# A change to a kernel

A Trainium2 kernel in raw Bass. Each change is traced through the code before it is run; then its result is given, and at the end why.

## The inputs

From the reference program:

~~~python
D_MODEL = 1024
BATCH = 1
SEQ = 128
DEPTH = 1
DEC_BATCH = 1
DEC_SEQ = 1024
PAST_LEN = 128
GRID_W = 64
D_MIX = D_MODEL
D_HY = D_MIX // 2
D_ML = D_MIX - D_HY
ML_HEADS = 4
ML_HD = D_ML // ML_HEADS
CHUNK = 128
HY_BANDS = 16
HY_EMB = 2 * HY_BANDS + 1
HY_FFN = 64
HY_DECAY_TARGET = 1e-2
HY_FAST_DECAY_PCT = 0.3
HY_SLOW_DECAY_PCT = 1.5
HY_MIN_DECAY = math.log(HY_DECAY_TARGET) / HY_SLOW_DECAY_PCT
HY_MAX_DECAY = math.log(HY_DECAY_TARGET) / HY_FAST_DECAY_PCT
D_FF = 2816
N_GATES = 4 * ML_HEADS
N_IN = 3 * D_HY + 4 * D_ML + N_GATES
N_MOD = 6 * D_MODEL
EPS = 1e-6
F32 = jnp.float32
kernel_name = 'hyena_mlstm_prefix_diffusion_step'
~~~

The reference program's inputs, by name, type and shape:

~~~text
x_prompt: float32 [1, 128, 1024]
x_sample: float32 [1, 1024, 1024]
state_mlstm_C: float32 [1, 1, 2, 4, 128, 128]
state_mlstm_n: float32 [1, 1, 2, 4, 128]
state_mlstm_m: float32 [1, 1, 2, 4]
c: float32 [1, 1024]
c_ctx: float32 [1024]
ada_w: float32 [1, 1024, 6144]
ada_b: float32 [1, 6144]
norm_mix_w: float32 [1, 1024]
w_in: float32 [1, 1024, 3600]
b_gate: float32 [1, 16]
hy_conv_w: float32 [1, 3, 1536]
hy_conv_b: float32 [1, 1536]
hy_filt_w1: float32 [1, 33, 64]
hy_filt_b1: float32 [1, 64]
hy_filt_w2: float32 [1, 64, 64]
hy_filt_b2: float32 [1, 64]
hy_filt_w3: float32 [1, 64, 64]
hy_filt_b3: float32 [1, 64]
hy_filt_w4: float32 [1, 64, 1024]
hy_freq: float32 [1, 64]
hy_bias: float32 [1, 512]
ml_conv_w: float32 [1, 3, 1024]
ml_conv_b: float32 [1, 1024]
ml_norm_w: float32 [1, 512]
w_out: float32 [1, 1024, 1024]
norm_ffn_w: float32 [1, 1024]
ffn_w_up: float32 [1, 1024, 5632]
ffn_conv_w: float32 [1, 3, 3, 5632]
ffn_conv_b: float32 [1, 5632]
ffn_w_down: float32 [1, 2816, 1024]
final_norm_w: float32 [1024]
~~~

## The kernel

This version passes the check below. Parts that the changes do not touch are left out, as marked.

~~~python
import math
from contextlib import ExitStack
import numpy as np
import concourse.bass as bass
from concourse import mybir
F32 = mybir.dt.float32
F32R = mybir.dt.float32r
ALU = mybir.AluOpType
ACT = mybir.ActivationFunctionType
P = 128
D = 1024
KD = D // P
LS, LP = 1024, 128
T = LS + LP
NB, BW = 3, 384
assert NB * BW == T
DH = 512
CH = DH // P
HEADS, HD = 4, 128
DFF = 2816
JF = DFF // P
QOFF, KOFF, VOFF, OOFF, GOFF = 3 * DH, 4 * DH, 5 * DH, 6 * DH, 7 * DH
W_IN_UNITS = [DH, DH + 256, 2 * DH, 2 * DH + 256, 0, 256] + [QOFF + 256 * i for i in range(8)]
EPS = 1e-6
UNIT = 2048
NT = T // P
ROWS = 64
PK = HEADS * NT
# ... lines 29 to 47 left out
def positions(L):
# ... lines 49 to 53 left out
    deltas = np.abs(lin(dmin, dmax, DH))
    decay = np.exp((-t * deltas[None, :]).astype(np.float64)).astype(np.float32)
    return z, decay
def constants():
    zs, ds = positions(LS)
    zp, dp = positions(LP)
    zT = np.zeros((P, DH + LP))
    zT[0:33] = np.concatenate([zs[0:DH], zp], 0).T
    zT[64:97, 0:DH] = zs[DH:].T
# ... lines 63 to 70 left out
    for kt in range(2):
        rows = slice(P * kt, P * kt + P)
        for a in range(2):
            for r in range(4):
                for b in range(2):
                    fwd_units[kt, :, a, r, b, :] = turn[a][r][rows, P * b:P * b + P].T
# ... lines 77 to 81 left out
    prompt = np.stack([c.T, sn.T, c * (2.0 / 256), sn * (2.0 / 256)], 1).reshape(P, 4 * P)
# ... lines 83 to 111 left out
    def load(self, sp, u, src, view=None):
# ... lines 113 to 131 left out
def load_forward(sp, ring, io, u, at=0):
# ... lines 133 to 138 left out
def load_w_out(sp, ring, io, u, at=0):
    ring.load(sp, at + u, io["w_out"][0, :, 256 * u:256 * u + 256].rearrange("(k p) c -> p k c", p=P), lambda r: cols(r, 256))
def weigh_rows(nc, mem, raw, done):
    for h in range(HEADS):
# ... lines 143 to 225 left out
WT = T + GAP
# ... lines 227 to 236 left out
def project_and_hyena(nc, io, mem, dram, x, h_hi, h_lo, stage, first_memory, last_out):
# ... lines 238 to 241 left out
    with Phase(nc, "hyf") as mid:
        vs = mid.sb("v_spectrum", [P, 8, DH // 2])
        cross = mid.sb("cross", [P, 8, DH // 2])
        ks = mid.sb("k_spectrum", [P, 8, DH // 2])
        v_hi = mid.sb("v_hi", [P, NT, DH], F32R)
        v_lo = mid.sb("v_lo", [P, NT, DH], F32R)
        c_hi = mid.sb("c_hi", [P, UNIT // 2], F32R)
        c_lo = mid.sb("c_lo", [P, UNIT // 2], F32R)
    with Phase(nc, "hyi") as late:
        i_hi = late.sb("i_hi", [P, 2, UNIT], F32R)
        i_lo = late.sb("i_lo", [P, 2, UNIT], F32R)
        y_hi = late.sb("y_hi", [P, 2 * DH], F32R)
        y_lo = late.sb("y_lo", [P, 2 * DH], F32R)
        y_raw = late.sb("y_raw", [P, 2 * DH])
        even = late.sb("even", [P, CH, DH])
        conv_p = late.sb("conv_p", [P, DH])
        value = late.sb("value", [P, T])
        x0 = late.sb("x0", [P, 2, T])
# ... lines 260 to 262 left out
    with Phase(nc, "proj") as ph:
# ... lines 264 to 328 left out
        rows_out = ph.sem("scan_rows_out")
# ... lines 330 to 333 left out
        ends, after, starts = chunks[:, 0:2, :], chunks[:, 2, :], chunks[:, 3, :]
        start, end, wc, m0 = (small[:, i:i + 1] for i in range(4))
        DIRS = (slice(0, PK), slice(64, 64 + PK))
        ROWS_OF = (slice(0, HEADS), slice(32, 32 + HEADS))
        def in_time(a, d):
            return a if d == 0 else a[:, ::-1]
        def packed(row):
            return row.rearrange("h (c t) -> (h c) t", t=P)
# ... lines 342 to 436 left out
        def by_two(a):
            return a[:].rearrange("p a c -> p (a c)").rearrange("p (t c) -> p t c", c=DH)
        blk = ph.block()
        @blk.sync
        def _(sp):
# ... lines 442 to 446 left out
            def store(n):
# ... lines 448 to 450 left out
                if k == "tokens":
# ... lines 452 to 456 left out
                    sp.dma_start(dram[name][3 * b:3 * b + 3, :, off:off + 256].rearrange("t p c -> p t c"),
# ... lines 458 to 467 left out
                dst = dram[k][b % CH]
                sp.dma_start(dst[:, 0:LS], src[:, 0:LS]).then_inc(sem, 16)
                sp.dma_start(dst[:, LS:T], src[:, PROMPT]).then_inc(sem, 16)
            def load_spectrum(kt):
                if kt < 0:
                    sp.wait_ge(gated, CH)
                    sp.dma_start(by_two(ks)[:, 0:2], dram["kt_prompt"]).then_inc(k_in, 16)
                else:
                    sp.wait_ge(folded, kt + 1)
                    sp.dma_start(ks[:], dram["kt"][kt]).then_inc(k_in, 16)
            def store_spectrum(kt):
                sp.wait_ge(folded, kt + 2)
                if kt < 0:
                    sp.dma_start(dram["yp"], by_two(vs)[:, 0:2]).then_inc(spectrum_out, 16)
                else:
                    sp.dma_start(dram["ys"][kt], tiles(kt)[0][:]).then_inc(spectrum_out, 16)
# ... lines 484 to 492 left out
            def load_y(g):
                if g == 0:
                    sp.wait_ge(sums_done, 9)
                    sp.wait_ge(spectrum_out, 16)
                    sp.dma_start(y_raw[:].rearrange("p (t c) -> p t c", c=DH), dram["yp"]).then_inc(y_in, 16)
                    return
                sp.wait_ge(spectrum_out, 16 * 5)
                sp.wait_ge(y_lo_done, g)
                p, c = (g - 1) // CH, (g - 1) % CH
                dst = y_raw[:].rearrange("p (k a c) -> p k a c", k=2, a=4)
                for kt in range(2):
                    src = dram["ys"][2 * kt + c // 2]
                    sp.dma_start(dst[:, kt], src[:, 4 * p:4 * p + 4, (c % 2) * P:(c % 2 + 1) * P]).then_inc(y_in, 16)
            def load_block(c):
                if c:
                    sp.wait_ge(finished, c)
                if c >= 2:
                    sp.wait_ge(y_out, 16 * (c - 1))
                for n in (hv_items[c], x0_items[c]):
                    s = count(n, *STORED) - 1
                    sp.wait_ge(stored[s % ST], 32 * (s // ST + 1))
                sp.dma_start(value[:], dram["hv"][c]).then_inc(v_in, 16)
                sp.dma_start(x0[:, c % 2, :], dram["x0"][c]).then_inc(v_in, 16)
            def store_block(c):
                if c >= CH:
                    return
                sp.wait_ge(finished, c + 1)
                sp.dma_start(dram["y"][c], x0[:, c % 2, :]).then_inc(y_out, 16)
            def gate_transfers(n):
                if n == 3:
                    sp.wait_ge(evac, count(2, "gates", "tokens"))
                    for i in range(2):
                        for d in range(2):
                            p0 = 64 * i + 32 * d
                            sp.dma_start(dram["gate_rows"][i, d], mem["gates"][p0:p0 + HEADS, :]).then_inc(gates_out, 16)
                if n == 22:
                    sp.wait_ge(gates_out, 64)
                    sp.wait_ge(rows_clear, 3)
                    for i, dst in enumerate((gi, gf)):
                        for d in range(2):
                            sp.dma_start(dst[DIRS[d], :], packed(dram["gate_rows"][i, d])).then_inc(gates_in, 16)
                    for d in range(2):
                        sp.dma_start(m0[ROWS_OF[d], :], io["state_mlstm_m"][0, 0, d].rearrange("(h o) -> h o", o=1)).then_inc(m0_in, 16)
                if n == 26:
                    sp.wait_ge(gate_max, 1)
                    for d in range(2):
                        last = (P - 1) * (1 - d)
                        for i, src in enumerate((g_max, g_b)):
                            sp.dma_start(dram["chunk_ends"][i, d].rearrange("(p o) -> p o", o=1), src[DIRS[d], last:last + 1])\
                              .then_inc(ends_out, 16)
                    sp.wait_ge(ends_out, 64)
                    for d in range(2):
                        for i in range(2):
                            sp.dma_start(ends[ROWS_OF[d], i, :], dram["chunk_ends"][i, d].rearrange("(h c) -> h c", c=NT))\
                              .then_inc(ends_in, 16)
                if n == 28:
                    sp.wait_ge(starts_made, 1)
                    for d in range(2):
                        sp.dma_start(dram["chunk_starts"][d].rearrange("(h c) -> h c", c=NT), starts[ROWS_OF[d], :])\
                          .then_inc(starts_out, 16)
                    sp.wait_ge(starts_out, 32)
                    for d in range(2):
                        sp.dma_start(start[DIRS[d], :], dram["chunk_starts"][d].rearrange("(p o) -> p o", o=1)).then_inc(starts_in, 16)
                if n == 31:
# ... lines 557 to 563 stand in the diff
                sp.wait_ge(c_lo_done, max(1, h - 1))
                half = slice(UNIT // 2 * ((h - 1) % 2), UNIT // 2 * ((h - 1) % 2) + UNIT // 2)
                sp.dma_start(constant_raw(h), io["k_fwd"][(h - 1) // 4][:, half]).then_inc(c_in[constant_kind(h)], 16)
            for n in range(len(items)):
                u = items[n][2]
                if n in (13, 15):
                    load_constants(5 if n == 13 else 6)
                if n == first_item(u):
                    if u + 2 < len(units):
                        weights_ready(sp, u + 1)
                        c0 = units[u + 2]
                        sp.dma_start(cols(raw(u + 2), 256), io["w_in"][0, :, c0:c0 + 256].rearrange("(k p) c -> p k c", p=P))\
                          .then_inc(loaded, 16)
                if n == 4:
                    sp.dma_start(constant_raw(0), io["k_prompt"]).then_inc(c_in[0], 16)
                if n == 9:
                    load_spectrum(-1)
                if n == 10:
                    load_constants(1)
                    load_constants(2)
                if n in (11, 19):
                    store_spectrum((n - 13) // 2)
                if n == 11:
                    load_spectrum(0)
                if n == 19:
                    load_inverse(0)
                    load_y(0)
                if n in (21, 22):
                    load_inverse(n - 20)
                if 21 <= n <= 28:
                    load_y(n - 20)
                if n == 27:
                    weights_ready(sp, 13)
                    sp.wait_ge(i_lo_done, 3)
                    for i in range(2):
                        sp.dma_start(cols(mem["w_raw"][:, i, :], 256), io["w_out"][0, :, 256 * i:256 * i + 256]
                                     .rearrange("(k p) c -> p k c", p=P)).then_inc(w_out_in, 16)
                if n > 26:
                    store_block(n - 27)
                if 26 <= n < 30:
                    load_block(n - 26)
                gate_transfers(n)
                if kind(n) in STORED:
                    store(n)
                if n in (13, 15, 17):
# ... lines 609 to 615 stand in the diff
            for i in range(ST):
                sp.wait_ge(stored[i], 32 * ((total - i + ST - 1) // ST))
        @blk.gpsimd
        def _(pool):
            nc.gpsimd.memset(gw[:], 0.0).then_inc(gw_zero, 1)
            nc.gpsimd.memset(gb[:], 0.0).then_inc(gw_zero, 1)
            def split_unit_lo(u):
                pool.wait_ge(w_hi_done, u)
                dst = mem["w_lo"][:, split_at(u), :]
                nc.gpsimd.tensor_tensor(dst, raw(u), mem["w_hi"][:, split_at(u), :].bitcast(F32), ALU.subtract)\
                  .then_inc(w_lo_done, 1)
            for n in range(CHUNKS):
                if lo_splitter(n) == "pool":
                    split_chunk_lo(nc.gpsimd, n)
                if n == 18:
                    split_unit_lo(1)
            pool.wait_ge(gw_hi, 1)
            nc.gpsimd.tensor_tensor(gl[:], gw[:], gh[:].bitcast(F32), ALU.subtract).then_inc(gw_lo, 1)
            def split_constants_lo(h):
                pool.wait_ge(c_hi_done, h + 1)
                n = constant_width(h)
                nc.gpsimd.tensor_tensor(c_lo[:, 0:n], constant_raw(h), c_hi[:, 0:n].bitcast(F32), ALU.subtract).then_inc(c_lo_done, 1)
            def constants_between(n, i):
                what, r = part_at(n, i)
                if what == "prompt":
                    split_constants_lo(1)
                if what == "sums" and r < 7:
                    split_constants_lo(r + 2)
            for n in range(len(items)):
                u = items[n][2]
                if n == 10:
                    split_constants_lo(0)
                constants_between(n, 0)
                if n == 21:
                    pool.wait_ge(sums_done, 9)
                    for a in (gi, gf, small):
                        nc.gpsimd.memset(a[:], 0.0).then_inc(rows_clear, 1)
                if kind(n) == "k":
                    pool.wait_ge(silued, count(n, "q", "k"))
                    nc.gpsimd.tensor_scalar(stage_of(n), stage_of(n), HD ** -0.5, 0.0, ALU.mult, ALU.add).then_inc(scaled, 1)
                if n == last_item(u) and u + 2 < len(units):
                    split_unit_lo(u + 2)
                constants_between(n, 2)
            pool.wait_ge(w_out_hi, 1)
            nc.gpsimd.tensor_tensor(mem["w_lo"][:, 1, :], mem["w_raw"][:, 1, :], mem["w_hi"][:, 1, :].bitcast(F32), ALU.subtract)
        @blk.tensor
        def _(pe):
            def norm_chunk(n):
                g, k = n // KD, n % KD
                if n >= 2:
                    pe.wait_ge(full_done, n - 1)
                for i, t in enumerate(GROUPS[g]):
                    last = nc.tensor.transpose(ps[:, 6 + n % 2, i * P:(i + 1) * P], x[:, t, k * P:(k + 1) * P], mem["ident"][:])
                last.then_inc(turned, 1)
            def block_pieces(n, w_hi, w_lo, pieces, chunks):
                out = product_at(n)
                return product(nc, [out[:, a:z] for a, z in pieces], w_hi, w_lo, lambda k, i: h_hi[:, k, pieces[i][0]:pieces[i][1]],
                               lambda k, i: h_lo[:, k, pieces[i][0]:pieces[i][1]], chunks,
                               first=chunks[0] == 0, last=chunks[-1] == KD - 1)
            def weights(n):
# ... lines 676 to 704 left out
            def sums(h):
# ... lines 706 to 718 left out
                on = slice(half * (DH // 2), (half + 1) * (DH // 2))
                for i in range(2):
                    for q in range(2):
                        r = residue(sine, i, q)
                        last = product(nc, [ps[:, 6 + i, q * (DH // 2):(q + 1) * (DH // 2)]], lambda t: ch[:, 2 * r + t, :],
# ... lines 724 to 726 left out
            def transform_back(g):
# ... lines 728 to 736 left out
                if g == 0:
                    yh, yl = (a[:].rearrange("p (t c) -> p t c", c=DH) for a in (y_hi, y_lo))
# ... lines 739 to 792 left out
        def _(act):
# ... lines 794 to 881 left out
            for n in range(len(items)):
# ... lines 883 to 894 left out
                if k == "gates":
                    out = product_at(n)
                    nc.scalar.activation(mem["gates"][:, 0:LS], out[:, 0:LS], ACT.Identity, bias=gb[:, 0:1])
                    nc.scalar.activation(mem["gates"][:, LS:T], out[:, PROMPT], ACT.Identity, bias=gb[:, 0:1]).then_inc(evac, 1)
# ... lines 899 to 922 left out
        def _(dve):
# ... lines 924 to 997 left out
            def finish(c):
# ... lines 999 to 1006 left out
                step.do(stt(out=value[:, LS:T], in0=conv_p[:, c * P:(c + 1) * P], scalar=gain_p, in1=value[:, LS:T],
# ... lines 1008 to 1044 left out
            def gate_parts(n):
# ... lines 1046 to 1051 left out
                if n == 25:
# ... lines 1053 to 1058 left out
                    for d, on in enumerate(DIRS):
# ... lines 1060 to 1062 left out
                    for d, on in enumerate(DIRS):
# ... lines 1064 to 1080 left out
                if n == 29:
# ... lines 1082 to 1085 left out
                    for d, on in enumerate(DIRS):
# ... lines 1087 to 1122 left out
FW = DH + LP
def modulation_and_taps(nc, io, mem, k_hi, k_lo):
# ... lines 1125 to 1128 left out
    with Phase(nc, "filt") as ph:
# ... lines 1130 to 1134 left out
        w4 = ph.sb("w4", [P, 2 * DH])
        w4_pm = ph.sb("w4_pm", [P, 2, DH])
# ... lines 1137 to 1141 left out
        summed = ph.sb("summed", [P, 2, 2, DH])
        largest = ph.sb("largest", [P, DH])
        decay = ph.sb("decay", [P, 2, DH])
        size = ph.sb("size", [P, 2, 2, DH])
        arg, turns = (size[:].rearrange("p a b c -> p (a b c)")[:, i * FW:(i + 1) * FW] for i in range(2))
        absum = ph.sb("absum", [P, 2, DH])
# ... lines 1148 to 1151 left out
        rows_in = ph.sem("rows_in")
# ... lines 1153 to 1206 left out
        def positions_of(j):
            if j == NT - 1:
                return 0, slice(DH, FW)
# ... lines 1210 to 1215 left out
        def _(sp):
# ... lines 1217 to 1228 left out
            for p in range(PARTS):
# ... lines 1230 to 1236 left out
                if p == 2:
                    sp.wait_ge(zeroed, 1)
                    for dst, src in loads:
                        sp.dma_start(dst, src).then_inc(rows_in, 16)
# ... lines 1241 to 1243 left out
        def _(pool):
# ... lines 1245 to 1248 left out
            a, b = w4[:, 0:DH], w4[:, DH:2 * DH]
# ... lines 1250 to 1263 left out
        def _(pe):
# ... lines 1265 to 1301 left out
            for layer in range(1, 3):
                mlp_layer(layer)
                if layer == 2:
                    pe.wait_ge(rows_in, 16 * n_rows)
# ... lines 1306 to 1462 left out
def filter_spectra(nc, io, mem, dram, x_hi, x_lo, norm, stage):
    STEPS4 = [(kt, half) for kt in range(2) for half in range(2)]
    HC2 = DH // 2
    with Phase(nc, "kt") as ph:
# ... lines 1467 to 1479 left out
        prompt = stage[:, 0, 0:2 * DH].rearrange("p (a c) -> p a c", a=2)
# ... lines 1481 to 1487 left out
        def _(sp):
# ... lines 1489 to 1494 left out
            sp.dma_start(dram["kt_prompt"], prompt).then_inc(prompt_out, 16)
            for n in range(4):
                sp.wait_ge(spec_done, n + 1)
                sp.dma_start(dram["kt"][n], spec[:, n % 2]).then_inc(spec_out[n % 2], 16)
# ... lines 1499 to 1538 left out
            ring.split_hi(act, 2)
            for g in range(12):
                n = g // 3
                act.wait_ge(full, g + 2)
                if n and g % 3 == 0:
                    act.wait_ge(spec_done, n)
                if n and g % 3 == 2:
                    act.wait_ge(read, g - 2)
                nc.scalar.activation(low_part(g).rearrange("p a c -> p (a c)"), pair(g)[:, 1, :], ACT.Copy).then_inc(odd, 1)
                if g == 7:
                    ring.split_hi(act, 3)
                if g % 3 == 2:
                    if n >= 2:
                        norm.take_root(act, n - 2)
                    if n >= 1:
                        norm.squares(act, n - 1)
            norm.take_root(act, 2)
        @blk.vector
        def _(dve):
            step = Chain(dve, step_sem)
            tt = nc.vector.tensor_tensor
            dve.wait_ge(full, 1)
            nc.vector.tensor_copy(prompt, pair(2)).then_inc(prompt_read, 1)
            for g in range(12):
                n = g // 3
                bank, low = pair(g)[:, 0, :].rearrange("p (a c) -> p a c", c=HC2), low_part(g)
                dve.wait_ge(odd, g + 1)
                if g % 3 < 2:
                    m = g % 3
                    step.do(tt(parts[:, 4 * m:4 * m + 2, :], bank, low, ALU.add))
                    tt(low[:, m, :], bank[:, m, :], low[:, m, :], ALU.subtract).then_inc(read, 1)
                    continue
                tt(parts[:, 3:7:3, :], bank, low, ALU.subtract).then_inc(read, 1)
                dve.wait_ge(read, g + 1)
                if n >= 2:
                    dve.wait_ge(spec_out[n % 2], 16)
                butterflies(step, tt, spec[:, n % 2], parts)
                dve.sem_inc(spec_done, 1)
                if n >= 2:
                    norm.scale(dve, n - 2)
                if n >= 1:
                    norm.mean(dve, n - 1)
            norm.scale(dve, 2)
G_SRC, G_FLOOR, G_STATE = range(3)
def chunk_units():
    units = [(0, 8, 0, True), (1, 8, 0, True)]
    for j in range(8):
        units += [(0, j, 1, j < 7), (1, 7 - j, 1, j < 7)]
    return units
def phase_mixer(nc, io, mem, dram, x, mean_sq, last_out):
    with Phase(nc, "mlstm") as outer:
        hacc = outer.sb("h", [P, NT, HEADS, HD])
        C = outer.sb("C", [P, 2, 8, HD + 1])
        sum_sq = outer.sb("sum_sq", [P, NT, HEADS])
        parts_in = {c: outer.sem(f"output_parts_in{c}") for c in range(NT)}
        chunk_scan(nc, io, mem, dram, x, hacc, C, sum_sq, parts_in, last_out)
        mixer_output(nc, io, mem, dram, x, hacc, C, sum_sq, parts_in, mean_sq)
def chunk_scan(nc, io, mem, dram, x, hacc, C, sum_sq, parts_in, last_out):
    ps = mem["psum"]
    units = chunk_units()
    N = len(units)
# ... lines 1600 to 1606 stand in the diff
            order.append(un[1])
    first_unit = {c: min(n for n, un in enumerate(units) if un[1] == c) for c in order}
    second_unit = {c: max(n for n, un in enumerate(units) if un[1] == c) for c in order}
    def is_first(n):
        return first_unit[units[n][1]] == n
    def updates_before(n):
        return sum(1 for i in ups if i < n)
    def updates_upto_same(n):
        d, c, s, _ = units[n]
        last = [i for i in ups if i < n and units[i][0] == d and units[i][2] == s]
        return updates_before(last[-1]) + 1 if last else 0
    with Phase(nc, "scan") as ph:
        mask = ph.sb("mask", [P, 2, P])
        col = ph.sb("col", [P, 3, P])
        wcb = ph.sb("wcb", [P, P])
        q, k = x[:, 0:HC, :], x[:, HC:KD, :]
        kn = ph.sb("k_tok", [P, NT, HC, HD])
        v = ph.sb("v", [P, NT, HC, HD + 1])
        c_rows = ph.sb("c_rows", [P, 8, HD])
        n_rows = ph.sb("n_rows", [8, HD])
        spread = ph.sb("rows_spread", [P, RB, 2, HC, P])
        top = ph.sb("top", [P, 2, HC, P])
        dec = ph.sb("decay", [P, 2, HC, P])
        prob = ph.sb("prob", [P, 2, HC, P])
        qw = ph.sb("weighted_q", [P, 2, HC, P])
        wv = ph.sb("weighted_v", [P, 2, HC, E])
        den = ph.sb("den", [P, 2, HC])
        first_exp = ph.sb("first_exp", [P, 1])
        square = ph.sb("square", [P, HC, HD])
        squared = ph.sem("squared")
        w_out_hi = ph.sem("w_out_hi")
        mask_in = ph.sem("mask_in")
        chunk_in = [ph.sem(f"keys_and_queries_in{c}") for c in range(NT)]
        v_in = [ph.sem(f"values_in{c}") for c in range(NT)]
        c_in = ph.sem("state_in")
        cleared = ph.sem("state_cleared")
        ones_set = ph.sem("ones_set")
        col_turned = ph.sem("gate_columns_transposed")
        col_done = ph.sem("gate_columns_copied")
        k_turned = ph.sem("keys_transposed")
        k_copied = ph.sem("keys_copied")
        c_turned = ph.sem("state_transposed")
        c_copied = ph.sem("state_copied")
        rows_in = [ph.sem(f"rows_in{i}") for i in range(RB)]
        score = ph.sem("scores_done")
        top_done = ph.sem("top_done")
        dec_done = ph.sem("decay_done")
        prob_done = ph.sem("prob_done")
        qw_done = ph.sem("weighted_q_done")
        wv_done = ph.sem("weighted_v_done")
        num_done = ph.sem("numerators_done")
        den_done = ph.sem("denominators_done")
        state_mm = ph.sem("state_product_done")
        state_done = ph.sem("state_updated")
        set_done = ph.sem("h_set")
        add_done = ph.sem("h_added")
        step_sem = ph.sem("dve_step")
        B_S, B_N, B_C = 0, 2, 6
        blk = ph.block()
        def heads(bank):
            return ps[:, bank, :].rearrange("p (h d) -> p h d", h=HC)
        def wide(bank, h):
            return ps[:, bank + h // 2, (h % 2) * E:(h % 2) * E + E]
        def at_heads(a, d, c):
            return a[:, 64 * d + c:64 * d + c + 3 * NT + 1:NT]
        def wait_out(eng, n):
            if is_first(n):
                eng.wait_ge(set_done, sum(is_first(i) for i in range(n + 1)))
            else:
                eng.wait_ge(add_done, sum(not is_first(i) for i in range(n + 1)))
        def keys_before(n):
            return sum(1 for c in order if first_unit[c] <= n)
        @blk.sync
        def _(sp):
            def load_chunk(c):
                tok = slice(c * P, (c + 1) * P)
                sp.dma_start(k[:, :, tok], dram["k"][:, :, tok].rearrange("h p t -> p h t")).then_inc(chunk_in[c], 16)
                sp.dma_start(q[:, :, tok], dram["q"][:, :, tok].rearrange("h p t -> p h t")).then_inc(chunk_in[c], 16)
                sp.dma_start(v[:, c, :, 0:HD], dram["v"][c].rearrange("p (h d) -> p h d", h=HEADS)).then_inc(v_in[c], 16)
            def load_rows(n):
                d, c, s, up = units[n]
# ... lines 1688 to 1696 stand in the diff
            load_rows(1)
            sp.dma_start(c_rows[:], io["state_mlstm_C"][0, 0].rearrange("d h e k -> e (d h) k")).then_inc(c_in, 16)
            sp.dma_start(n_rows[:], io["state_mlstm_n"][0, 0].rearrange("d h k -> (d h) k")).then_inc(c_in, 16)
            load_chunk(order[1])
            load_rows(2)
            load_chunk(order[2])
            def load_parts(c):
                tok = slice(c * P, (c + 1) * P)
                sp.wait_ge(score, second_unit[c] + 1)
                sp.wait_ge(qw_done, second_unit[c] + 1)
                sp.dma_start(q[:, :, tok], dram["y"][0:CH, :, tok].rearrange("k p t -> p k t")).then_inc(parts_in[c], 16)
                sp.dma_start(k[:, :, tok], dram["o"][c].rearrange("p (h d) -> p h d", h=HC)).then_inc(parts_in[c], 16)
            sp.wait_ge(last_out, 64)
            for n in range(3, N + 3):
                if n < len(order):
                    load_chunk(order[n])
                if n < N:
                    load_rows(n)
                for c in order:
                    if second_unit[c] == n - 3:
                        load_parts(c)
        @blk.tensor
        def _(pe):
            def scores(n):
                d, c, s, up = units[n]
                tok = slice(c * P, (c + 1) * P)
                pe.wait_ge(chunk_in[c], 32)
                if n >= 2:
                    pe.wait_ge(prob_done, n - 1)
                if n >= 1:
                    pe.wait_ge(k_copied, keys_before(n - 1))
                for h in range(HC):
                    ins = nc.tensor.matmul(heads(B_S + n % 2)[:, h, :], k[:, h, tok], q[:, h, tok], start=True, stop=True)
                ins.then_inc(score, 1)
            def turn_keys(c, bank):
                pe.wait_ge(chunk_in[c], 32)
                for h in range(HC):
                    ins = nc.tensor.transpose(heads(bank)[:, h, :], k[:, h, c * P:(c + 1) * P], mem["ident"][:])
                ins.then_inc(k_turned, 1)
            for i, src in enumerate((0, 1, 2)):
                nc.tensor.transpose(ps[:, 2, i * P:(i + 1) * P], mem["gates"][:, src * P:(src + 1) * P], mem["ident"][:])
            nc.tensor.matmul(ps[:, 2, 3 * P:4 * P], mem["ones"][:], mem["gates"][:, 3 * P:4 * P], start=True, stop=True)\
              .then_inc(col_turned, 1)
            def turn_state():
                pe.wait_ge(c_in, 32)
                for i in range(8):
                    nc.tensor.transpose(ps[:, B_C + i // 4, (i % 4) * P:(i % 4 + 1) * P], c_rows[:, i, :], mem["ident"][:])
                nc.tensor.transpose(ps[:, 5, 0:8], n_rows[:], mem["ident"][0:8, 0:8]).then_inc(c_turned, 1)
            scores(0)
            turn_keys(order[0], 1)
            for n in range(N):
                d, c, s, up = units[n]
                num = B_N + 2 * (n % 2)
                if n + 1 < N:
                    scores(n + 1)
                pe.wait_ge(prob_done, n + 1)
                if n + 1 < N and n >= 1 and is_first(n + 1):
                    turn_keys(units[n + 1][1], B_S + n % 2)
                if n == 0:
                    pe.wait_ge(col_done, 1)
                    pe.wait_ge(ones_set, 1)
                    pe.wait_ge(cleared, 1)
                if n >= 2:
                    wait_out(pe, n - 2)
                pe.wait_ge(qw_done, n + 1)
                if updates_upto_same(n):
                    pe.wait_ge(state_done, updates_upto_same(n))
                pe.wait_ge(v_in[c], 16)
                for h in range(HC):
                    nc.tensor.matmul(wide(num, h), prob[:, n % 2, h, :], v[:, c, h, :], start=True, stop=False)
                    ins = nc.tensor.matmul(wide(num, h), qw[:, n % 2, h, :], C[:, s, 4 * d + h, :], start=False, stop=True)
                ins.then_inc(num_done, 1)
                if n == 0:
                    turn_state()
                    pe.wait_ge(c_copied, 3)
                if up:
                    j = updates_before(n)
                    pe.wait_ge(wv_done, j + 1)
                    pe.wait_ge(k_copied, keys_before(n))
                    if j >= 1:
                        pe.wait_ge(state_done, j)
                    for h in range(HC):
                        ins = nc.tensor.matmul(wide(B_C, h), kn[:, c, h, :], wv[:, j % 2, h, :], start=True, stop=True)
                    ins.then_inc(state_mm, 1)
        @blk.gpsimd
# ... lines 1782 to 1788 stand in the diff
                                        mask[:, d, :].unsqueeze(1).broadcast_to([P, HC, P]), ALU.add).then_inc(top_done, 1)
            nc.gpsimd.memset(v[:, :, :, HD:HD + 1], 1.0).then_inc(ones_set, 1)
            nc.gpsimd.memset(C[:, 0], 0.0).then_inc(cleared, 1)
            pool.wait_ge(mask_in, 16)
            masked(0)
            masked(1)
            pool.wait_ge(col_done, 1)
            for n in range(N):
                d, c, s, up = units[n]
                if n + 1 < N and n >= 1:
                    masked(n + 1)
                if n >= 2:
                    pool.wait_ge(num_done, n - 1)
                pool.wait_ge(chunk_in[c], 32)
                nc.gpsimd.tensor_tensor(qw[:, n % 2], q[:, :, c * P:(c + 1) * P], spread[:, n % RB, 1], ALU.mult)\
                  .then_inc(qw_done, 1)
                if up:
                    j = updates_before(n)
                    if j >= 2:
                        pool.wait_ge(state_mm, j - 1)
                    if n == 0:
                        pool.wait_ge(ones_set, 1)
                    pool.wait_ge(v_in[c], 16)
                    w = at_heads(col[:, G_STATE, :], d, c).unsqueeze(2).broadcast_to([P, HC, E])
                    nc.gpsimd.tensor_tensor(wv[:, j % 2], v[:, c], w, ALU.mult).then_inc(wv_done, 1)
            pool.wait_ge(w_out_hi, 1)
            nc.gpsimd.tensor_tensor(mem["w_lo"][:, 0, :], mem["w_raw"][:, 0, :], mem["w_hi"][:, 0, :].bitcast(F32), ALU.subtract)
        @blk.scalar
        def _(act):
            def copy_keys(i):
                act.wait_ge(k_turned, i + 1)
                c = order[i]
                bank = 1 if i == 0 else B_S + (first_unit[c] - 1) % 2
                nc.scalar.activation(kn[:, c], heads(bank), ACT.Copy).then_inc(k_copied, 1)
            def squares(n):
                c = units[n][1]
                if second_unit[c] == n:
                    wait_out(act, n)
                    for h in range(HC):
                        nc.scalar.activation(square[:, h, :], hacc[:, c, h, :], ACT.Square, accum_out=sum_sq[:, c, h:h + 1])\
                          .then_inc(squared, 1)
                    act.wait_ge(squared, HC * (1 + sum(1 for m in second_unit.values() if m < n)))
            def decays(n):
                act.wait_ge(top_done, n + 1)
                if n >= 2:
                    act.wait_ge(prob_done, n - 1)
                d, c, s, up = units[n]
                for h in range(HC):
                    r = 64 * d + NT * h + c
                    ins = nc.scalar.activation(dec[:, n % 2, h, :], top[:, n % 2, h, :], ACT.Exp, scale=-1.0,
                                               bias=col[:, G_SRC, r:r + 1])
                ins.then_inc(dec_done, 1)
            def set_h(n):
                act.wait_ge(den_done, n + 1)
                num = B_N + 2 * (n % 2)
                for h in range(HC):
                    ins = nc.scalar.activation(hacc[:, units[n][1], h, :], wide(num, h)[:, 0:HD], ACT.Copy,
                                               scale=den[:, n % 2, h:h + 1])
                ins.then_inc(set_done, 1)
            nc.scalar.activation(first_exp[:], mem["ones"][:, 0:1], ACT.Exp)
# ... lines 1849 to 1869 left out
        def _(dve):
# ... lines 1871 to 1884 left out
            for n in range(N):
# ... lines 1886 to 1891 left out
                if up:
                    j, r0 = updates_before(n), 4 * d
                    dve.wait_ge(state_mm, j + 1)
                    for h in range(HC):
# ... lines 1896 to 1913 left out
                for h in range(HC):
# ... lines 1915 to 1918 left out
def mixer_output(nc, io, mem, dram, x, hacc, C, ss, parts_in, mean_sq):
    ps = mem["psum"]
    HC = HEADS
# ... lines 1922 to 1924 left out
    y_raw, o = x[:, 0:HC, :], x[:, HC:KD, :]
    with Phase(nc, "mixer") as ph:
        full = ph.sem("product_done")
        ring = WeightRing(nc, ph, mem, lambda u: (full, 2 * (u + 1)), ahead=2)
        y_hi = ph.sb("y_hi", [P, KD, T], F32R)
        y_lo = ph.sb("y_lo", [P, KD, T], F32R)
        sum_sq = ph.sb("sum_sq", [P, T])
        square = ph.sb("square", [P, T])
# ... lines 1933 to 1983 left out
        def _(pe):
            def turn_chunk(t):
# ... lines 1986 to 1988 left out
                for h in range(HC):
# ... lines 1990 to 2012 left out
            for i in range(2):
                for h in range(HC):
# ... lines 2015 to 2048 left out
        def _(act):
            def hyena_hi(k):
                nc.scalar.activation(y_hi[:, k, :], y_raw[:, k, :], ACT.Copy).then_inc(hy_hi, 1)
            def mlstm_hi(t):
                act.wait_ge(turned, t + 1)
                nc.scalar.activation(y_hi[:, HC:KD, chunk_at(t)], ps[:, 6 + t % 2, :].rearrange("p (h t) -> p h t", t=P), ACT.Copy)\
# ... lines 2055 to 2110 left out
        def _(dve):
# ... lines 2112 to 2116 left out
            def gate(t):
                c = order[t]
                dve.wait_ge(parts_in[c], 32)
                for h in range(HC):
# ... lines 2121 to 2123 left out
            def mlstm_lo(t):
                dve.wait_ge(ml_hi, t + 1)
                tt(y_lo[:, HC:KD, chunk_at(t)], ps[:, 6 + t % 2, :].rearrange("p (h t) -> p h t", t=P),
                   y_hi[:, HC:KD, chunk_at(t)].bitcast(F32), ALU.subtract).then_inc(ml_lo, 1)
# ... lines 2128 to 2171 left out
def add_gated(nc, ps_slot, x, gate):
# ... lines 2173 to 2176 left out
    return stt(out=x[:, LS:T], in0=ps_slot[:, 2, 256:BW], scalar=gate[:, 1:2], in1=x[:, LS:T], op0=ALU.mult, op1=ALU.add)
def feed_forward(nc, io, mem, x, token_mean, h_hi, h_lo):
# ... lines 2179 to 2182 left out
    PIECES = ((0, 320), (320, 832), (832, T))
# ... lines 2184 to 2186 left out
    with Phase(nc, "mlp") as ph:
        acc_a = ph.sb("acc_a", [P, 2, T])
        acc_v = mem["w_raw"][:, 1, 0:T]
        g_hi = ph.sb("g_hi", [P, 4, T], F32R)
        g_lo = ph.sb("g_lo", [P, 4, T], F32R)
# ... lines 2192 to 2305 left out
        def product_at(n):
            a = 3 * 512 * (n % 2) + LEAD
            return flat[:, a:a + T]
# ... lines 2309 to 2323 left out
        def _(sp):
# ... lines 2325 to 2327 left out
            sp.dma_start(norm_w, io["final_norm_w"].rearrange("(o c) -> o c", o=1).broadcast_to([P, D])).then_inc(norm_w_in, 16)
# ... lines 2329 to 2433 left out
        def _(dve):
            stt = nc.vector.scalar_tensor_tensor
            steps = [0]
            def tap(i, loc, acc, t, before):
# ... lines 2438 to 2454 left out
                if dy == 0:
                    out = acc[:, LS + c0:T - max(0, dx)]
                    if dx > 0:
                        dve.wait_ge(tap_done, done - 1)
                    stt(out=out, in0=up_at[:, LS + c0 + dx:T - max(0, dx) + dx], scalar=weight(i, loc, t), in1=out,
# ... lines 2460 to 2554 left out
        def _(pe):
# ... lines 2556 to 2571 left out
            def spread(p):
# ... lines 2573 to 2579 left out
                                           start=True, stop=True)
                ins.then_inc(spread_done, 1)
            def down_third(m, wh, wl, gh, gl, c, chunks):
                _, b = down_place(m)
                if m >= 2:
                    pe.wait_ge(added, m - 1)
                product(nc, [ps[:, 6 + m % 2, 0:BW]], lambda k: wh[:, k, c:c + P], lambda k: wl[:, k, c:c + P],
                        lambda k, _: gh[:, k, b * BW:(b + 1) * BW], lambda k, _: gl[:, k, b * BW:(b + 1) * BW],
                        chunks).then_inc(down_done, 1)
            def pair_downs(pair):
                pe.wait_ge(g_lo_done, 4 * pair + 4)
                for half in range(2):
                    u = unit("d", pair, half)
                    ready(u)
                    wh, wl = cols(w_hi[:, u % 2, :], 512), cols(w_lo[:, u % 2, :], 512)
                    for n in range(THIRDS // 2):
                        down_third(THIRDS * pair + THIRDS // 2 * half + n, wh, wl, g_hi, g_lo, P * (n // 3), range(4))
            spread(0)
            spread(1)
            for n in range(CHUNKS):
                wait_h_lo(pe, n)
                for loc in range(2):
                    up_product(0, loc, PIECES[n // KD:n // KD + 1], [n % KD])
                if n == KD - 1:
                    spread(2)
            for i in range(STEPS):
                if i:
                    up_product(i, 0)
                    up_product(i, 1)
                if has_downs(i):
                    pair_downs(i // 2 - 1)
                up_product(i, 2)
                up_product(i, 3)
            pair_downs(PAIRS - 1)
            u = unit("e", 0)
            ready(u)
            pe.wait_ge(g_lo_done, 2 * STEPS)
            wh, wl = cols(w_hi[:, u % 2, :], D), cols(w_lo[:, u % 2, :], D)
            for n in range(THIRDS):
                down_third(FIRST + n, wh, wl, h_hi, h_lo, P * (n % KD), range(2))
                for t in range(NT):
                    if tile_after(t) == FIRST + n:
                        pe.wait_ge(added, FIRST + KD * (t // 3 + 1))
                        if t >= 3:
                            pe.wait_ge(scaled, t - 2)
                        for k in range(KD):
                            last = nc.tensor.transpose(tile_banks(t)[:, k // 4, (k % 4) * P:(k % 4 + 1) * P],
                                                       x[:, k, t * P:(t + 1) * P], mem["ident"][:])
                        last.then_inc(turned, 1)
OUTS = [("y_prompt", (1, LP, D)), ("y_sample", (1, LS, D)), ("new_C", (1, 1, 2, HEADS, HD, HD)),
        ("new_n", (1, 1, 2, HEADS, HD)), ("new_m", (1, 1, 2, HEADS))]
def build(nc, io):
    with ExitStack() as ctx:
        def sb(name, shape, dt=F32):
            return ctx.enter_context(nc.sbuf_tensor(name, shape, dt))
        mem = {"psum": ctx.enter_context(nc.psum_tensor("psum", [P, 8, 512], F32)),
               "par": sb("par", [P, NPAR]), "mod": sb("mod", [P, 48, 2]),
               "gain_mix": sb("gain_mix", [P, KD, 2]), "gain_ffn": sb("gain_ffn", [P, KD, 2]),
               "ident": sb("ident", [P, P]), "ones": sb("ones", [P, P]),
               "filter_gain": sb("filter_gain", [P, 2 * CH]),
               "w_raw": sb("w_raw", [P, 2, UNIT]), "w_hi": sb("w_hi", [P, 2, UNIT], F32R),
# ... lines 2641 to 2647 stand in the diff
            @blk.vector
            def _(dve):
                nc.vector.memset(mem["ones"][:], 1.0)
        with ExitStack() as early:
            front = early.enter_context(Phase(nc, "front"))
            last_out = front.sem("last_gates_out")
            with Phase(nc, "head") as head:
                big_hi, big_lo = (head.sb(n, [P, KD * HT], F32R) for n in ("big_hi", "big_lo"))
                k_hi, k_lo = (b[:, 0:KD * T].rearrange("p (i t c) -> p i t c", i=2, t=NT) for b in (big_hi, big_lo))
                h_hi, h_lo = (b[:].rearrange("p (k t) -> p k t", k=KD) for b in (big_hi, big_lo))
                modulation_and_taps(nc, io, mem, k_hi, k_lo)
                mem["gates"] = front.sb("gates", [P, T], side="right")
                stage = head.sb("stage", [P, 2, WT], side="right")
                with Phase(nc, "rownorm") as ph:
                    norm = RowNorm(nc, io, ph)
                    filter_spectra(nc, io, mem, dram, k_hi, k_lo, norm, stage)
                    first_memory = project_memory(nc, ph)
                project_and_hyena(nc, io, mem, dram, norm.x, h_hi, h_lo, stage, first_memory, last_out)
            with Phase(nc, "tail") as outer:
                x = outer.sb("x", [P, KD, T])
                mean_sq = outer.sb("mean_sq", [P, NT])
                phase_mixer(nc, io, mem, dram, x, mean_sq, last_out)
                early.close()
                with Phase(nc, "ffn") as mid:
                    h_hi = mid.sb("h_hi", [P, KD, T], F32R)
                    h_lo = mid.sb("h_lo", [P, KD, T], F32R)
                    feed_forward(nc, io, mem, x, mean_sq, h_hi, h_lo)
        Phase.cleared.close()
        Phase.cleared = None
def kernel(**inputs):
    import concourse.bacc as bacc
    from concourse.bass_utils import run_bass_kernel_spmd
    nc = bacc.Bacc("TRN2", target_bir_lowering=False, num_devices=1)
    arrays = {n: np.ascontiguousarray(a) for n, a in inputs.items()}
    arrays.update(constants())
    io = {n: nc.dram_tensor(n, a.shape, F32, kind="ExternalInput").ap() for n, a in arrays.items()}
    for n, shape in OUTS:
        io[n] = nc.dram_tensor(n, shape, F32, kind="ExternalOutput").ap()
    build(nc, io)
    r = run_bass_kernel_spmd(nc, [arrays], core_ids=[0])
    return tuple(np.asarray(r.results[0][n]) for n, _ in OUTS)
~~~

## The check

Each version is built for the chip and then run in the instruction-level simulator with its race detector on. The run must end, and the outputs must be finite and agree with the reference within bounds. A version can fail by a data race, a semaphore race, a deadlock, NaN or inf, wrong values, a read of memory that it has not written, or a refusal by the build. The simulator fills memory that was never written with NaN and refuses most reads of bytes that still belong to an earlier tile.

## Change 1, to the kernel above

~~~diff
--- before.py
+++ after.py
@@ -557,7 +557,9 @@
                     sp.wait_ge(gate_exp, 4)
                     for i, src in enumerate((g_top, g_inter)):
                         for d in range(2):
-                            sp.dma_start(packed(dram["scan_rows"][i, HEADS * d:HEADS * d + HEADS, :]), src[DIRS[d], :]).then_inc(rows_out, 16)
+                            for h in range(HEADS):
+                                p0 = DIRS[d].start + NT * h
+                                sp.dma_start(dram["scan_rows"][d, :, i, h, :], src[p0:p0 + NT, :]).then_inc(rows_out, 16)
                     for d in range(2):
                         sp.dma_start(io["new_m"][0, 0, d].rearrange("(h o) -> h o", o=1), after[ROWS_OF[d], NT - 1:NT]).then_inc(rows_out, 16)
             def load_constants(h):
@@ -609,7 +611,7 @@
                     kt = (n - 13) // 2
                     store_spectrum(kt)
                     load_spectrum(kt + 1)
-            sp.wait_ge(rows_out, 16 * 6)
+            sp.wait_ge(rows_out, 16 * (4 * HEADS + 2))
             sp.wait_ge(w_out_in, 32)
             sp.wait_ge(y_out, 16 * CH)
             total = count(len(items) - 1, *STORED) - ST
@@ -1600,7 +1602,7 @@
     ups = [n for n, un in enumerate(units) if un[3]]
     HC = HEADS
     E = HD + 1
-    RB = 3
+    RB = 4
     order = []
     for un in units:
         if un[1] not in order:
@@ -1688,9 +1690,8 @@
                 if n >= RB:
                     sp.wait_ge(top_done, n - RB + 1)
                     sp.wait_ge(qw_done, n - RB + 1)
-                for i in range(2):
-                    src = dram["scan_rows"][i:i + 1, HC * d:HC * d + HC, c * P:(c + 1) * P]
-                    sp.dma_start(spread[:, n % RB, i], src.broadcast_to([P, HC, P])).then_inc(rows_in[n % RB], 16)
+                src = dram["scan_rows"][d, c:c + 1].rearrange("o i h t -> o (i h t)").broadcast_to([P, 2 * HC * P])
+                sp.dma_start(spread[:, n % RB].rearrange("p i h t -> p (i h t)"), src).then_inc(rows_in[n % RB], 16)
             load_rows(0)
             sp.dma_start(mask[:], io["k_mask"]).then_inc(mask_in, 16)
             load_chunk(order[0])
@@ -1782,7 +1783,7 @@
         def _(pool):
             def masked(n):
                 d, c, s, up = units[n]
-                pool.wait_ge(rows_in[n % RB], 32 * (n // RB + 1))
+                pool.wait_ge(rows_in[n % RB], 16 * (n // RB + 1))
                 if n >= 2:
                     pool.wait_ge(dec_done, n - 1)
                 nc.gpsimd.tensor_tensor(top[:, n % 2], spread[:, n % RB, 0],
@@ -2641,7 +2642,7 @@
                "w_lo": sb("w_lo", [P, 2, UNIT], F32R)}
         dram = {n: nc.dram_tensor(f"scratch_{n}", shape, F32).ap() for n, shape in dict(
             x0=(CH, P, T), hv=(CH, P, T), q=(CH, P, T), k=(CH, P, T),
-            v=(NT, P, DH), o=(NT, P, DH), y=(KD, P, T), scan_rows=(2, 2 * HEADS, T),
+            v=(NT, P, DH), o=(NT, P, DH), y=(KD, P, T), scan_rows=(2, NT, 2, HEADS, P),
             kt=(4, P, 8, DH // 2), kt_prompt=(P, 2, DH), ys=(4, P, 8, DH // 2), yp=(P, 2, DH), gate_rows=(2, 2, HEADS, T), chunk_ends=(2, 2, PK), chunk_starts=(2, PK)).items()}
         with Phase(nc, "init") as ph:
             blk = ph.block()
~~~

### Trace

1. The diff, hunk by hunk.
 - Projection, n == 31: four stores of `src[DIRS[d], :]` become sixteen stores of nine partitions each, all on `rows_out`.
 - End of that sync program: the wait goes from `16 * 6` to `16 * (4 * HEADS + 2)`.
 - Scan: `RB` goes from 3 to 4, which touches `spread` and the list `rows_in`.
 - `load_rows`: two broadcast DMAs become one of 1024 floats per partition.
 - `masked`: the wait goes from 32 to 16 per round.
 - DRAM scratch `scan_rows` goes from `(2, 8, T)` to `(2, NT, 2, HEADS, P)`, that is (2, 9, 2, 4, 128).

2. Stores, by shape. NT = 1152/128 = 9 and PK = 36. `dram["scan_rows"][d, :, i, h, :]` is [9, 128] with row step 1024 and a contiguous last dim. `src[p0:p0 + NT, :]` has nine partitions. For d=0, h=0 they are 0..8; for d=0, h=3 they are 27..35; for d=1, h=3 they are 91..99. Together they cover `DIRS` = 0..35 and 64..99 exactly. Dim 0 alone steps partitions, so the address rule for SBUF-side DMAs holds.

3. Stores, by meaning. `packed` orders rows as `(h c)`, so partition start + 9h + c holds head h, chunk c. The new store puts that row at `[d, c, i, h]`. Example: `g_inter`, i=1, d=1, h=2, c=4 is partition 64+18+4 = 86, stored at [1, 4, 1, 2]. The old store put it at [1, 6, 512:640]. Reversal of time is not touched by either form. The sixteen destinations are disjoint, so no order among them is needed.

4. Is the source complete? `sp.wait_ge(gate_exp, 4)` still stands before the loop. The lines that increment it are left out, but the new stores read the same partitions of `g_top` and `g_inter` as the old four did.

5. The count of `rows_out`. 2 values of i, 2 of d and 4 of h give 16 stores; `new_m` adds 2. That is 18 DMAs, 288 in all, and 16 * (16 + 2) = 288. The wait needs every completion. Nine partitions use fewer than 16 engines, but the Trainium skill's DMA page says the issuing sequencer supplies the other increments, and that the full count means all data has landed. Since 288 is the sum of all increments, no subset of transfers can satisfy it. Closed.

6. Could the scan read the rows before they land? `load_rows` is in a later block on the same sync engine, which has passed the 288 wait. The order comes from that completion wait and not from queue position. Closed by `sp.wait_ge(rows_out, 16 * (4 * HEADS + 2))`.

7. The load. `dram["scan_rows"][d, c:c + 1]` is [1, 2, 4, 128] with steps 512, 128, 1 in the last three dims, so `(i h t)` merges to 1024 contiguous floats. It is broadcast to [128, 1024]; a repeated source is allowed. The destination `spread[:, n % RB]` is [128, 2, 4, 128], also contiguous per partition, and flattens to 1024. Element 512i + 128h + t is the same on both sides. `masked` takes i=0, which is `g_top`; `qw` takes i=1, which is `g_inter`. Values match the old ones.

8. Does every unit find its chunk? Units 0 and 1 are (0, 8) and (1, 8), then (0, 0), (1, 7) and so on, N = 18. The last, n=17, is (1, 0). The largest c is 8, inside the nine rows of dim 1. Both d indices are inside size 2.

9. `rows_in` by hand. Slots 0..3 take n=0..3, and each gets 16.
 - n=0: wait 16 on slot 0. n=4: wait 32 on slot 0. n=17: slot 1, 17//4 = 4, wait 80; loads 1, 5, 9, 13, 17 give 80.
 - Can a later load fill an earlier wait? Load 4 on slot 0 first waits for `top_done` >= 1, and `masked(0)` increments that only after its own wait for 16. Thus two loads on one slot's semaphore are never in flight together. Closed.

10. Reuse of a slot. For n >= 4 the lines `sp.wait_ge(top_done, n - RB + 1)` and `sp.wait_ge(qw_done, n - RB + 1)` cover the printed readers of unit n-4. At n=4 both thresholds are 1; at n=10 they are 7; at n=17 they are 14. `qw` has no direct row wait, yet `masked(n)` waits earlier in Pool's program, so the rows have landed. Any reader in the left-out vector lines cannot be checked.

11. Deadlock? Sync in trip n=4 needs `masked(0)` and `qw` 0. These need rows 0 and 1, the mask and chunk 8, all issued before the loop, and `col_done`. In trip 17 it needs unit 13. `load_parts` for unit n-3 runs after `load_rows(n)`, as before. A deeper ring only loosens the row waits. No cycle.

12. Space: `spread` grows from 12288 to 16384 bytes.
 - Scan buffers: 1024+1536+512+18432+18576+4096+512+16384+4·4096+4128+32+4+2048 = 83668.
 - `h`, `C`, `sum_sq`: 18432+8256+144 = 26832. `x`, `mean_sq`: 36900. `gates`: 4608. Printed `mem` without `par`: 50720.
 - Sum 202728 plus `par`, against about 212,800 usable.
 - `NPAR` is left out, but the unchanged feed-forward needs 50720+36900+73728+46080 = 207428 plus `par`, which bounds `par` by about 5,400. The scan then needs at most about 208,100, short of padding. It fits by about 4.6 KiB.

13. Does the growth move a buffer onto bytes still being read? The end of projection waits for all but the last `ST` stores, and `sp.wait_ge(last_out, 64)` comes only before trip 3. `stage` lies on the right, below `gates`. If those last stores read it, its bottom is about 212,800-4608-9216-8·GAP, or about 199,000-8·GAP. The left side now ends at 198120 plus `par`, where `square` is last. `squares(1)` is not ordered behind `last_out` by a printed line. An overlap needs `par` + 8·GAP above about 900 bytes. `NPAR`, `GAP`, the store's source and the placement rule of `Phase` are left out, so this stays open as a risk and not a finding.

14. Weighing. Layout, counts, ring reuse and capacity all close on printed lines. The riskiest new access in the diff itself is the single broadcast load into a reused slot, closed by the `top_done` and `qw_done` waits. The remaining doubt is a possible data race between the last `stage` stores and shifted scan buffers, which the printed lines do not establish. The forecast is a pass, with a race as the main alternative.

Verdict before the run: it passes the check (chance of passing: 66 in 100).

### Result

The version passed the check. It also gave the right result on a Trainium2 chip.

## Why change 1 passed

A near version failed with a semaphore race:

~~~text
SemaphoreRace: SP (I-1631) waits for semaphore $234 proj_scan_rows_out >= 96, which can be met by SP (I-1606) (incremented it to 16), SP (I-1607) (incremented it to 32), SP (I-1608) (incremented it to 48), SP (I-1609) (incremented it to 64), SP (I-1610) (incremented it to 80), SP (I-1611) (incremented it to 96) and also by SP (I-1618) (incremented it to 208), SP (I-1619) (incremented it to 224), SP (I-1620) (incremented it to 240), SP (I-1621) (incremented it to 256), SP (I-1622) (incremented it to 272), SP (I-1623) (incremented it to 288): on hardware the wait may pass after either.
~~~

From that version to this one:

~~~diff
--- before.py
+++ after.py
@@ -612,5 +612,5 @@
                     store_spectrum(kt)
                     load_spectrum(kt + 1)
-            sp.wait_ge(rows_out, 16 * 6)
+            sp.wait_ge(rows_out, 16 * (4 * HEADS + 2))
             sp.wait_ge(w_out_in, 32)
             sp.wait_ge(y_out, 16 * CH)
~~~

The easiest place to break this change was the drain of `rows_out`. One store per direction and tensor became one per head: 2·2·4 = 16 stores, plus two for `new_m`, so 18 DMAs and 288 in total. `sp.wait_ge(rows_out, 16 * (4 * HEADS + 2))` asks for all 288. The scan's `load_rows` reads `scan_rows` from DRAM later on the same engine, and this wait is the printed line that puts the landed stores before that read.

The near version differs only here: it kept `16 * 6`, the right total for the old 4 + 2 DMAs. Its message says that the wait for 96 can be met by I-1606 to I-1611 and also by I-1618 to I-1623. A third of the increments is enough, and any DMAs may supply them. The rule is in the message and in the Trainium skill's DMA page: the queue does not order a DMA's read or write after an earlier DMA's write, and only the full count shows that all data landed. An early read of `scan_rows` on a chip is possible by that rule, but not run.

The other count changed correctly too. One load per unit now feeds `rows_in[n % RB]`, and `16 * (n // RB + 1)` matches it. The reuse waits on `top_done` and `qw_done` keep successive loads of one slot apart. Stores and load agree on `[d, c, i, h, t]`.

The trace in hindsight. The forecast was right. Step 5 decided it: 18 DMAs give 288, "no subset of transfers can satisfy it", which is exactly what the near version lost. Step 6 tied that wait to the scan's reads. The recount agrees: 288, slot 1 reaching 80 at n=17, thresholds 1, 7 and 14, 202728 bytes plus `par`, and the margin of about 900.

Step 13 rested on left-out `NPAR`, `GAP`, the store's source and the placement rule, and rightly stayed open. The pass shows that the race detector reported no such overlap in this build; it does not give the layout, and the chip's right result is one outcome, not a proof of order. Step 10's doubt about readers of `spread` in left-out vector lines likewise drew no report. Step 12's conclusion that the scan fits is confirmed by the build.

To carry over. When a DMA is split into several or several are merged on one semaphore, recount every increment and check that each wait for the completion of them all asks for the full new total, since a smaller threshold can be met by any of the transfers that nothing orders.
